# A change to a kernel

A Trainium2 kernel in Tile for eight cores. Each change is traced through the code before it is run; then its result is given, and at the end why.

## The inputs

From the reference program:

~~~python
D_MODEL = 1024
BATCH = 1
SEQ = 1024
DEPTH = 2
CHUNK = 64
Q_BLOCK = 128
RMS_EPS = 1e-6
ROPE_BASE = 10000.0
RET_HEADS = 8
RET_QK_DIM = D_MODEL // RET_HEADS
RET_V_DIM = 2 * RET_QK_DIM
RET_QK_WIDTH = RET_HEADS * RET_QK_DIM
RET_WIDTH = RET_HEADS * RET_V_DIM
RET_IN = 2 * RET_QK_WIDTH + 2 * RET_WIDTH
MLA_HEADS = 8
MLA_NOPE = 128
MLA_ROPE = 64
MLA_V = 128
MLA_WIDTH = MLA_HEADS * MLA_V
Q_LORA = 384
KV_LORA = 256
MLA_IN = Q_LORA + MLA_WIDTH
kernel_name = 'yoco_retention_mla_sandwich'
_drawn_inputs = setup_float32
def setup_float32(seed: int = 0) -> dict:
    key = jax.random.key(0)
    ks = jax.random.split(key, 20)
    n_a = DEPTH // 2
    n_b = DEPTH - n_a
    f32 = jnp.float32
    def w(k, shape, fan_in):
        return jax.random.normal(k, shape, f32) * (fan_in ** -0.5)
    def gain(k, shape):
        return 1.0 + 0.02 * jax.random.normal(k, shape, f32)
    return {
        'x': jax.random.normal(ks[0], (BATCH, SEQ, D_MODEL), f32),
        'g_pre_a': gain(ks[1], (n_a, D_MODEL)),
        'w_in_a': w(ks[2], (n_a, D_MODEL, RET_IN), D_MODEL),
        'gn_gain_a': gain(ks[3], (n_a, RET_WIDTH)),
        'w_out_a': w(ks[4], (n_a, RET_WIDTH, D_MODEL), RET_WIDTH),
        'g_post_a': gain(ks[5], (n_a, D_MODEL)),
        'g_kv': gain(ks[6], (D_MODEL,)),
        'w_kv_a': w(ks[7], (D_MODEL, KV_LORA + MLA_ROPE), D_MODEL),
        'g_kv_lat': gain(ks[8], (KV_LORA,)),
        'w_uk': w(ks[9], (KV_LORA, MLA_HEADS * MLA_NOPE), KV_LORA),
        'w_uv': w(ks[10], (KV_LORA, MLA_WIDTH), KV_LORA),
        'g_pre_b': gain(ks[11], (n_b, D_MODEL)),
        'w_in_b': w(ks[12], (n_b, D_MODEL, MLA_IN), D_MODEL),
        'g_q_lat': gain(ks[13], (n_b, Q_LORA)),
        'w_uq': w(ks[14], (n_b, Q_LORA, MLA_HEADS * (MLA_NOPE + MLA_ROPE)), Q_LORA),
        'w_out_b': w(ks[15], (n_b, MLA_WIDTH, D_MODEL), MLA_WIDTH),
        'g_post_b': gain(ks[16], (n_b, D_MODEL)),
    }
def setup_float32(seed=0):
    import zlib
    import numpy as np
    out = dict(_drawn_inputs(seed))
    spreads = {}
    factors = {'gn_gain_a': 3.107,
     'g_post_a': 2.823,
     'g_kv': 3.754,
     'g_kv_lat': 3.33,
     'g_pre_b': 3.41,
     'g_q_lat': 5.023,
     'g_post_b': 4.973}
    for name, (base, spread) in spreads.items():
        noise = np.random.default_rng([zlib.crc32(name.encode()), seed]).standard_normal(out[name].shape)
        drawn = base * np.exp(spread * noise) if base else spread * noise
        out[name] = __import__('jax').numpy.asarray(drawn.astype(out[name].dtype))
    for name, factor in factors.items():
        out[name] = (out[name] * factor).astype(out[name].dtype)
    return out
def setup_inputs():
    return {k: jnp.asarray(v).astype(jnp.bfloat16) for k, v in setup_float32(0).items()}
~~~

## The kernel

This version passes the check below. Parts that the changes do not touch are left out, as marked.

~~~python
import numpy as np
import ml_dtypes
import concourse.bass as bass
from concourse import mybir
from concourse.kernels.custom_comms.mesh import (
    tile_mesh_alltoall_device,
)
from concourse.libnrt import (
    PhysicalAddress,
    get_dma_mask_from_physical,
    logical_to_physical_core_id,
)
F32 = mybir.dt.float32
BF = mybir.dt.bfloat16
F16 = mybir.dt.float16
# ... lines 16 to 22 left out
def _tables():
    S, P = 1024, 128
# ... lines 25 to 29 left out
    qs = np.exp(log_g[:, None] * loc[None])[:, :, None]
# ... lines 31 to 39 left out
    qt = np.concatenate([cos, cos, -sin, sin], 1).reshape(8, P, 128).transpose(0, 2, 1)
    percore = np.concatenate([qs, ks, g128, pad, dm, kcs, qt], 2).astype(np.float32)
    inv = 10000.0 ** (-np.arange(64, dtype=np.float64) / 64)
    ang = pos[:, None] * inv[None]
    rt = np.stack([np.cos(ang), np.sin(ang)], 1).reshape(8, P, 2, 64).transpose(1, 0, 2, 3)
    rt = np.ascontiguousarray(rt).astype(np.float16)
    ident = np.eye(P)
    msk = np.where((m // 64 < n // 64), -1e30, 0.0)
    cst = np.concatenate([ident, msk], 1).astype(ml_dtypes.bfloat16)
    return percore, rt, cst, ident.astype(np.float16)
def gather0(tc, dsts, srcs):
    def phys(lg, node):
        return logical_to_physical_core_id(lg, node, trn_type="TRN2")
    route = get_dma_mask_from_physical
    with tc.collective(replica_groups=GROUPS, shared_outs=[d[:] for d in dsts], sems=len(dsts)) as cc:
        for arm in tc.SwitchCoreId([mybir.EngineType.Pool], n=256):
            rank = arm.logical % 8
            node = arm.node_id_4 & 1
            base = arm.logical - rank
            if rank:
                to = phys(base, node)
                pa = PhysicalAddress.from_phys(to)
                for d, s, sem in zip(dsts, srcs, cc.sems):
                    cc.remote_dma(d[:, rank - 1], s, remote_sem=sem, pid=pa.pnc, routing_id=pa.rid,
                                  dma_engine_mask=route(arm.pa.phys, to))
            else:
                cc.wait_entry_barrier(synchronizes=[d[:] for d in dsts])
                n = sum(bin(route(phys(base + r, node), arm.pa.phys)).count("1") for r in range(1, 8))
                for d, sem in zip(dsts, cc.sems):
                    cc.wait_inc(sem, n, acquire=[d[:]])
def kernel(tc, ins, outs):
    nc = tc.nc
    out = outs[0]
    percore, rt, cst, id16 = _tables()
    NPC = percore.shape[2]
    d_pc = nc.inline_tensor(percore, name="percore_tab")
    d_rt = nc.inline_tensor(rt, name="ret_rope_tab")
    d_cst = nc.inline_tensor(cst, name="ident_mask_tab")
    d_id = nc.inline_tensor(id16, name="ident_half_tab")
    pid = nc.sync.partition_id()
    pida = nc.scalar.partition_id()
    wp_cm = tc.sbuf_pool(name="w", bufs=1)
    ap_cm = tc.sbuf_pool(name="act", bufs=2)
    sp_cm = tc.sbuf_pool(name="small", bufs=4)
    xp_cm = tc.sbuf_pool(name="xp", bufs=1)
    wp, ap_, sp, xp = wp_cm.__enter__(), ap_cm.__enter__(), sp_cm.__enter__(), xp_cm.__enter__()
    x2 = ins["x"][0]
    wia = ins["w_in_a"][0]
    xo = wp.tile([128, 1024], BF, name="xo")
    xs = [wp.tile([128, 1024], BF, name=f"x{j}", tag=f"x{j}") for j in range(8)]
    cstt = wp.tile([128, 256], BF, name="cstt")
    ident, mask = cstt[:, 0:128], cstt[:, 128:256]
    idh = wp.tile([128, 128], F16, name="idh")
# ... lines 93 to 122 stand in the diff
    gkv = wp.tile([128, 8], BF, name="gkv")
    gpb = wp.tile([128, 8], BF, name="gpb")
    gql = wp.tile([128, 3], BF, name="gql")
    gkl = wp.tile([128, 2], BF, name="gkl")
    gpoa = wp.tile([128, 1024], BF, name="gpoa")
    gpob = wp.tile([128, 1024], BF, name="gpob")
    with nc.allow_non_contiguous_dma(reason="gains by partition"):
        nc.sync.dma_start(out=gng[:], in_=ins["gn_gain_a"][0][bass.ds(pid * 256, 256)].rearrange("(k p) -> p k", p=128))
    with nc.allow_non_contiguous_dma(reason="gains by partition"):
        nc.sync.dma_start(out=gkv[:], in_=ins["g_kv"].rearrange("(k p) -> p k", p=128))
        nc.sync.dma_start(out=gpb[:], in_=ins["g_pre_b"][0].rearrange("(k p) -> p k", p=128))
    wka = wp.tile([128, 8, 320], BF, name="wka")
    nc.sync.dma_start(out=wka[:], in_=ins["w_kv_a"].rearrange("(k p) c -> p k c", p=128))
    wib3 = ins["w_in_b"][0].rearrange("(k p) c -> p k c", p=128)
    wibq = wp.tile([128, 8, 384], BF, name="wibq")
    nc.sync.dma_start(out=wibq[:], in_=wib3[:, :, 0:384])
    wuq = wp.tile([128, 3, 8, 192], BF, name="wuq")
    nc.sync.dma_start(out=wuq[:], in_=ins["w_uq"][0].rearrange("(k p) (h c) -> p k h c", p=128, h=8))
    woa = [xp.tile([128, 4, 1024], BF, name=f"woa{k}") for k in range(4)]
    for k in range(4):
        nc.sync.dma_start(out=woa[k][:], in_=ins["w_out_a"][0][k * 512:(k + 1) * 512, :].rearrange("(k p) c -> p k c", p=128))
    with nc.allow_non_contiguous_dma(reason="gains by partition"):
        nc.sync.dma_start(out=gql[:], in_=ins["g_q_lat"][0].rearrange("(k p) -> p k", p=128))
        nc.sync.dma_start(out=gkl[:], in_=ins["g_kv_lat"].rearrange("(k p) -> p k", p=128))
    nc.sync.dma_start(out=gpoa[:], in_=ins["g_post_a"][0:1, :].to_broadcast([128, 1024]))
# ... lines 148 to 158 stand in the diff
            t = wp.tile([128, 1024], BF, name=f"wob{h}", tag=f"x{h}")
            d = nc.sync.dma_start(out=t[:], in_=ins["w_out_b"][0][h * 128:(h + 1) * 128, :])
            hold(d, after)
            wob.append(t)
        d = nc.sync.dma_start(out=gpob[:], in_=ins["g_post_b"][0:1, :].to_broadcast([128, 1024]))
        hold(d, after)
    def hold(d, after):
        tc.add_manual_dep(d.ins, after.ins.name, mybir.DependencyInfo(mybir.DependencyClass.Sync, mybir.DependencyReason.DATA), reason="load after exchange")
# ... lines 167 to 173 stand in the diff
    rh8 = wp.tile([128, 8], F32, name="rh8")
    ss8 = wp.tile([128, 8], F32, name="ss8")
    ms8 = wp.tile([128, 8], F32, name="ms8")
    ms4 = wp.tile([128, 8], F32, name="ms4")
    def stats(j0, j1):
        c = slice(j0, j1)
        for j in range(j0, j1):
            junk = ap_.tile([128, 1024], BF, name="junk", bufs=1)
            nc.scalar.activation(out=junk[:], in_=xs[j][:], func=ACT.Square, accum_out=ss8[:, j:j + 1])
        nc.vector.tensor_scalar(out=ms8[:, c], in0=ss8[:, c], scalar1=1.0 / 1024, scalar2=EPS, op0=ALU.mult, op1=ALU.add)
        nc.gpsimd.tensor_tensor(out=r8[:, c], in0=ms8[:, c], in1=neghalf[:, c], op=ALU.pow)
        nc.vector.tensor_scalar(out=sq8[:, c], in0=r8[:, c], scalar1=pc[:, 0:1], scalar2=None, op0=ALU.mult)
        nc.vector.tensor_scalar(out=sk8[:, c], in0=r8[:, c], scalar1=pc[:, 1:2], scalar2=None, op0=ALU.mult)
        nc.vector.tensor_scalar(out=ms4[:, c], in0=ms8[:, c], scalar1=4.0, scalar2=None, op0=ALU.mult)
        nc.vector.tensor_scalar(out=rh8[:, c], in0=r8[:, c], scalar1=0.5, scalar2=None, op0=ALU.mult)
    ysend = wp.tile([128, 8, 256], F16, name="ysend")
    yin = wp.tile([128, 8, 256], F16, name="yin")
    ps_cm = tc.psum_pool(name="ps", bufs=1)
    pp = ps_cm.__enter__()
    BUFS = {"A": 2, "B": 1, "C": 2, "D": 1, "E": 1, "F": 1}
    def bank(shape, dt, name, tag):
        return pp.tile(shape, dt, name=name, tag=tag, bufs=BUFS[tag])
    if True:
        xT, pqk, pvg, ev, Rs = {}, {}, {}, {}, {}
        def transposes(j):
            p = bank([128, 8, 128], BF, "xTp", "C")
            for k in range(8):
                nc.tensor.transpose(p[:, k, :], xs[j][:, k * 128:(k + 1) * 128], ident)
# ... lines 202 to 214 stand in the diff
            nc.scalar.activation(out=qk[:, 1].rearrange("p a b -> p (a b)"), in_=pqk[j][:, 128:256], func=ACT.Copy, scale=sk8[:, j:j + 1])
            v = ap_.tile([128, 256], F16, name="v", bufs=4)
            nc.scalar.activation(out=v[:], in_=pvg[j][:, 0:256], func=ACT.Copy, scale=r8[:, j:j + 1])
            th = ap_.tile([128, 256], F16, name="th")
            nc.scalar.activation(out=th[:], in_=pvg[j][:, 256:512], func=ACT.Tanh, scale=rh8[:, j:j + 1])
            u = ap_.tile([128, 256], F32, name="u", bufs=4)
            nc.vector.scalar_tensor_tensor(out=u[:], in0=th[:], scalar=1.0, in1=pvg[j][:, 256:512], op0=ALU.add, op1=ALU.mult)
            t1 = ap_.tile([128, 2, 2, 64], F16, name="t1")
            t2 = ap_.tile([128, 2, 2, 64], F16, name="t2")
            qr = ap_.tile([128, 2, 2, 64], F16, name="qr", bufs=4)
            cosb = rtt[:, j, 0:1, :].to_broadcast([128, 4, 64])
            sinb = rtt[:, j, 1:2, :].to_broadcast([128, 4, 64])
            f4 = "p a b c -> p (a b) c"
            nc.vector.tensor_tensor(out=t1[:].rearrange(f4), in0=qk[:].rearrange(f4), in1=cosb, op=ALU.mult)
            nc.vector.tensor_tensor(out=t2[:].rearrange(f4), in0=qk[:].rearrange(f4), in1=sinb, op=ALU.mult)
            nc.vector.tensor_tensor(out=qr[:, :, 0], in0=t1[:, :, 0], in1=t2[:, :, 1], op=ALU.subtract)
            nc.vector.tensor_tensor(out=qr[:, :, 1], in0=t1[:, :, 1], in1=t2[:, :, 0], op=ALU.add)
            ev[j] = (v, u, qr)
        ph = {}
        def phase1(j):
            v, u, qr = ev[j]
            qkTp = bank([128, 2, 128], F16, "qkTp", "C")
            for a in range(2):
                nc.tensor.transpose(qkTp[:, a, :], qr[:, a].rearrange("p a b -> p (a b)"), idh[:])
            qkT = ap_.tile([128, 2, 128], F16, name="qkT")
            nc.scalar.copy(out=qkT[:], in_=qkTp[:])
            ph[j] = qkT
        def phase1b(j):
            v, u, qr = ev[j]
            qkT = ph[j]
            sT = bank([128, 128], F32, "sT", "D")
            nc.tensor.matmul(sT[:], lhsT=qkT[:, 1, :], rhs=qkT[:, 0, :], start=True, stop=True)
            if j < 7:
                R = bank([128, 256], F32, "R", "F")
                if j > 0:
                    nc.tensor.matmul(R[:], lhsT=idh[:], rhs=Rs[j][:], start=True, stop=False)
                nc.tensor.matmul(R[:], lhsT=qr[:, 1].rearrange("p a b -> p (a b)"), rhs=v[:], start=(j == 0), stop=True)
                Rs[j + 1] = ap_.tile([128, 256], F16, name="Rsb")
                nc.scalar.activation(out=Rs[j + 1][:], in_=R[:], func=ACT.Copy, scale=pc[:, 2:3])
            PT = ap_.tile([128, 128], F16, name="PT")
            nc.vector.tensor_tensor(out=PT[:], in0=sT[:], in1=pc[:, 8:136], op=ALU.mult)
            ph[j] = (qkT, PT)
        def phase2(j):
            v, u, qr = ev[j]
            qkT, PT = ph[j]
            O = bank([128, 256], F32, "O", "E")
            if j > 0:
                nc.tensor.matmul(O[:], lhsT=qkT[:, 0, :], rhs=Rs[j][:], start=True, stop=False)
            nc.tensor.matmul(O[:], lhsT=PT[:], rhs=v[:], start=(j == 0), stop=True)
            st = sp.tile([128, 6], F32, name="st")
            nc.vector.bn_stats(out=st[:], in_=O[:])
            mv = sp.tile([128, 2], F32, name="mv")
            nc.vector.bn_aggr(out=mv[:], in_=st[:])
# ... lines 268 to 274 stand in the diff
        def phase3(j):
            z1, rs = ph[j]
            z = ap_.tile([128, 256], F16, name="z")
            nc.scalar.activation(out=z[:], in_=z1[:], func=ACT.Copy, scale=rs[:])
            yTp = bank([128, 2, 128], F16, "yTp", "C")
# ... lines 280 to 352 stand in the diff
        for qd in range(4):
            c = slice(qd * 256, (qd + 1) * 256)
            py = bank([128, 256], F32, "py", "AABD"[qd])
            mm(py, c)
            tt = ap_.tile([128, 256], F16, name="tt", bufs=4)
            nc.vector.tensor_tensor(out=tt[:], in0=py[:], in1=gain[:, c], op=ALU.mult)
            jk = ap_.tile([128, 512], BF, name="jk")
            nc.scalar.activation(out=jk[:, 0:256], in_=py[:], func=ACT.Square, accum_out=s4[:, 0, qd:qd + 1])
            t.append(tt)
            if each is not None:
                each(qd, c, tt, s4)
        return t, s4
    def y_scale(ssum, tag):
        m2 = sp.tile([128, 1], F32, name="m2" + tag)
        nc.vector.tensor_scalar(out=m2[:], in0=ssum, scalar1=1.0 / 1024, scalar2=EPS, op0=ALU.mult, op1=ALU.add)
        r2 = sp.tile([128, 1], F32, name="r" + tag)
        rsqrt(r2[:], m2[:])
        return r2
    def residual(t, r2, res, dst):
        for qd in range(4):
            c = slice(qd * 256, (qd + 1) * 256)
            nc.vector.scalar_tensor_tensor(out=dst[:, c], in0=t[qd][:], scalar=r2[:], in1=res[:, c], op0=ALU.mult, op1=ALU.add)
    def mm_a(py, c):
        for kt in range(16):
            mm = nc.tensor.matmul(py[:], lhsT=yin[:, kt // 2, (kt % 2) * 128:(kt % 2 + 1) * 128],
                                  rhs=woa[kt // 4][:, kt % 4, c], start=(kt == 0), stop=(kt == 15))
            if not wob:
                later_loads(mm)
    plq = bank([128, 384], F32, "plq", "E")
    plk = bank([128, 320], F32, "plk", "F")
    def lat_part(qd, c, tt, s4):
        p = bank([128, 2, 128], F16, "tTp", "C")
# ... lines 385 to 394 stand in the diff
        nc.vector.scalar_tensor_tensor(out=jv[:], in0=tt[:], scalar=2.0, in1=xo[:, c], op0=ALU.mult, op1=ALU.mult, accum_out=s4[:, 2, qd:qd + 1])
    t, s4 = quarters(mm_a, gpoa, "a", lat_part)
    s1 = sp.tile([128, 3], F32, name="s1a")
    nc.vector.reduce_sum(out=s1[:, 0:1], in_=s4[:, 0, :], axis=AX.X)
    r2 = y_scale(s1[:, 0:1], "a")
    nc.vector.reduce_sum(out=s1[:, 1:3], in_=s4[:, 1:3, :], axis=AX.X)
    e1 = sp.tile([128, 1], F32, name="e1")
    nc.vector.scalar_tensor_tensor(out=e1[:], in0=s1[:, 1:2], scalar=r2[:], in1=s1[:, 2:3], op0=ALU.mult, op1=ALU.add)
    lk = ap_.tile([128, 320], F16, name="lk", bufs=1)
    lq = ap_.tile([128, 384], F16, name="lq", bufs=1)
    nc.vector.scalar_tensor_tensor(out=lk[:], in0=plk[:], scalar=r2[:], in1=ak[:], op0=ALU.mult, op1=ALU.add)
    nc.vector.scalar_tensor_tensor(out=lq[:], in0=plq[:], scalar=r2[:], in1=aq[:], op0=ALU.mult, op1=ALU.add)
    e2 = sp.tile([128, 1], F32, name="e2")
    nc.vector.scalar_tensor_tensor(out=e2[:], in0=e1[:], scalar=r2[:], in1=sx[:], op0=ALU.mult, op1=ALU.add)
    m1 = sp.tile([128, 1], F32, name="m1")
    nc.vector.tensor_scalar(out=m1[:], in0=e2[:], scalar1=1.0 / 1024, scalar2=EPS, op0=ALU.mult, op1=ALU.add)
# ... lines 411 to 421 stand in the diff
        vv = sp.tile([128, 1], F32, name="v" + tag)
        nc.vector.scalar_tensor_tensor(out=vv[:], in0=s2[:], scalar=1.0 / n, in1=em[:], op0=ALU.mult, op1=ALU.add)
# ... lines 424 to 439 stand in the diff
    lp_cm = tc.sbuf_pool(name="lp", bufs=1, reuse_waits="tile")
    lp = lp_cm.__enter__()
    u2 = lp.tile([128, 8, 128], F16, name="u2")
    kvs = lp.tile([128, 8, 3, 128], F16, name="kvs")
    kvi = lp.tile([128, 8, 3, 128], F16, name="kvi")
    qsd = lp.tile([128, 8, 2, 128], F16, name="qsd")
# ... lines 446 to 461 stand in the diff
        for h in range(4):
            for a in range(2):
                nc.tensor.matmul(pk[:, h, :], lhsT=wuk[a][:, (hf * 4 + h) * 128:(hf * 4 + h + 1) * 128], rhs=lat[:, a, :], start=(a == 0), stop=(a == 1))
        nc.vector.tensor_tensor(out=kvs[:, h4, 0, :], in0=pk[:], in1=rbk[:].unsqueeze(1).to_broadcast([128, 4, 128]), op=ALU.mult)
        pv = bank([128, 4, 128], F32, "pv", "BD"[hf])
# ... lines 467 to 493 stand in the diff
        hnp = bank([128, 4, 128], F32, "hnp", "BD"[hf])
        for k in range(4):
            kk = hf * 4 + k
            nc.tensor.matmul(hnp[:, k, :], lhsT=h1[:, kk * 128:(kk + 1) * 128], rhs=dr1[:], start=True, stop=True)
# ... lines 498 to 512 stand in the diff
    def scores(j):
        nonlocal nb
        blocks = []
# ... lines 516 to 522 stand in the diff
            nc.tensor.matmul(sc[:, 0:e - b, :], lhsT=qi[:, j, 1, :], rhs=kvi[:, b:e, 2, :], start=False, stop=not last)
            if last:
                nc.tensor.matmul(sc[:, j - b, :], lhsT=ident, rhs=mask, start=False, stop=True)
            nc.vector.reduce_max(out=m2[:, b // 4:b // 4 + 1], in_=sc[:, 0:e - b, :], axis=AX.XY)
            blocks.append((b, e, sc))
        nm = sp.tile([128, 1], F32, name="nm")
        if len(blocks) == 2:
            nc.vector.tensor_scalar(out=nm[:], in0=m2[:, 0:1], scalar1=m2[:, 1:2], scalar2=-SC, op0=ALU.max, op1=ALU.mult)
        else:
            nc.vector.tensor_scalar(out=nm[:], in0=m2[:, 0:1], scalar1=-SC, scalar2=None, op0=ALU.mult)
        sct[j] = (blocks, nm)
    def softmax(j):
        blocks, nm = sct[j]
        sm = sp.tile([128, 2], F32, name="sm")
        Pt = ap_.tile([128, 8, 128], F16, name="Pt", bufs=3)
        for b, e, sc in blocks:
            nc.scalar.activation(out=Pt[:, b:e, :], in_=sc[:, 0:e - b, :], func=ACT.Exp, scale=SC, bias=nm[:], accum_out=sm[:, b // 4:b // 4 + 1])
        ri = sp.tile([128, 1], F32, name="ri")
        if len(blocks) == 2:
            s1 = sp.tile([128, 1], F32, name="s1")
            nc.vector.tensor_tensor(out=s1[:], in0=sm[:, 0:1], in1=sm[:, 1:2], op=ALU.add)
            nc.vector.reciprocal(out=ri[:], in_=s1[:])
# ... lines 545 to 567 stand in the diff
    softmax(order[0])
    for n, j in enumerate(order):
        if n + 2 < 8:
            scores(order[n + 2])
# ... lines 572 to 581 stand in the diff
    t, s4 = quarters(mm_b, gpob, "z")
# ... lines 583 to 592 stand in the diff
~~~

## The check

Each version is built for the chip and then run in the instruction-level simulator with its race detector on. The run must end, and the outputs must be finite and agree with the reference within bounds. A version can fail by a data race, a semaphore race, a deadlock, NaN or inf, wrong values, a read of memory that it has not written, or a refusal by the build. The simulator fills memory that was never written with NaN and refuses most reads of bytes that still belong to an earlier tile. Tile gives a tile its slot at its first write; tiles of one tag take their slots in the order in which the code first writes them, while other ready work may be reordered; a deadlock over slots is found when the kernel is built.

## Change 1, to the kernel above

~~~diff
--- before.py
+++ after.py
@@ -93,30 +93,27 @@
     pc = wp.tile([128, NPC], F32, name="pc")
     rtt = wp.tile([128, 8, 2, 64], F16, name="rtt")
     gpa = wp.tile([128, 8], BF, name="gpa")
-    wraw = [wp.tile([128, 2, 768], BF, name=f"wraw{k}", tag=f"wr{k}") for k in range(4)]
-    def load_win(k):
-        for a in range(2):
-            rows = wia[k * 256 + a * 128:k * 256 + (a + 1) * 128, :]
-            for eng, p_, lo, nb, b0, c in ((nc.sync, pid, 0, 6, 0, 128), (nc.scalar, pida, 256, 3, 1, 256)):
-                eng.dma_start(
-                    out=wraw[k][:, a, lo:lo + 2 * c].rearrange("p (b c) -> p b c", b=2),
-                    in_=rows.rearrange("p (b c) -> p b c", b=nb)[:, b0:b0 + 2, bass.ds(p_ * c, c)])
+    wraw = [wp.tile([128, 4, 768], BF, name=f"wraw{k}", tag=f"wr{k}") for k in range(2)]
+    def load_win(hf):
+        rows = wia[hf * 512:(hf + 1) * 512, :].rearrange("(k p) c -> p k c", p=128)
+        for eng, p_, lo, src, c in ((nc.sync, pid, 256, 2048, 256), (nc.scalar, pida, 512, 4096, 256),
+                                    (nc.sync, pid, 0, 0, 128), (nc.scalar, pida, 128, 1024, 128)):
+            eng.dma_start(out=wraw[hf][:, :, lo:lo + c], in_=rows[:, :, src:src + 8 * c][:, :, bass.ds(p_ * c, c)])
     def load_x(j):
         nc.sync.dma_start(out=xs[j][:], in_=x2[j * 128:(j + 1) * 128, :])
     nc.sync.dma_start(out=cstt[:], in_=d_cst[:, :])
     load_x(0)
-    load_x(1)
     with nc.allow_non_contiguous_dma(reason="gains by partition"):
         nc.scalar.dma_start(out=gpa[:], in_=ins["g_pre_a"][0].rearrange("(k p) -> p k", p=128))
     load_win(0)
+    load_x(1)
     load_win(1)
-    nc.scalar.dma_start(out=idh[:], in_=d_id[:, :])
-    nc.scalar.dma_start(out=pc[:], in_=d_pc[bass.ds(pida, 1)].squeeze(0))
     load_x(2)
-    load_win(2)
-    load_win(3)
-    nc.scalar.dma_start(out=rtt[:], in_=d_rt[:, :, :, :])
-    for j in range(3, 8):
+    load_x(3)
+    nc.sync.dma_start(out=idh[:], in_=d_id[:, :])
+    nc.sync.dma_start(out=pc[:], in_=d_pc[bass.ds(pid, 1)].squeeze(0))
+    nc.sync.dma_start(out=rtt[:], in_=d_rt[:, :, :, :])
+    for j in range(4, 8):
         load_x(j)
     nc.sync.dma_start(out=xo[:], in_=x2[bass.ds(pid * 128, 128), :])
     gng = wp.tile([128, 2], BF, name="gng")
@@ -148,11 +145,10 @@
     wibg = wp.tile([128, 8, 1024], BF, name="wibg")
     wuk, wuv, wob = [], [], []
     def late_loads():
-        for nm, lst, base in (("w_uk", wuk, 0), ("w_uv", wuv, 2)):
-            for a in range(2):
-                t = wp.tile([128, 1024], BF, name=f"{nm}{a}", tag=f"wr{base + a}")
-                nc.sync.dma_start(out=t[:], in_=ins[nm][a * 128:(a + 1) * 128, :])
-                lst.append(t)
+        for nm, lst, base in (("w_uk", wuk, 0), ("w_uv", wuv, 1)):
+            t = wp.tile([128, 2, 1024], BF, name=nm, tag=f"wr{base}")
+            nc.sync.dma_start(out=t[:], in_=ins[nm].rearrange("(a p) c -> p a c", p=128))
+            lst.extend([t[:, 0, :], t[:, 1, :]])
         nc.sync.dma_start(out=wibg[:], in_=wib3[:, :, 384:1408])
     def later_loads(after):
         for h in range(8):
@@ -167,7 +163,7 @@
     neghalf = wp.tile([128, 8], F32, name="neghalf")
     nc.gpsimd.memset(neghalf[:], -0.5)
     def rsqrt(o, i):
-        nc.gpsimd.tensor_tensor(out=o, in0=i, in1=neghalf[:, 0:1], op=ALU.pow)
+        return nc.gpsimd.tensor_tensor(out=o, in0=i, in1=neghalf[:, 0:1], op=ALU.pow)
     r8 = wp.tile([128, 8], F32, name="r8")
     sq8 = wp.tile([128, 8], F32, name="sq8")
     sk8 = wp.tile([128, 8], F32, name="sk8")
@@ -202,13 +198,13 @@
             xT[j] = xp.tile([128, 8, 128], F16, name=f"xT{j % 4}", tag=f"xT{j % 4}")
             nc.vector.tensor_tensor(out=xT[j][:], in0=p[:], in1=gpa[:].unsqueeze(2).to_broadcast([128, 8, 128]), op=ALU.mult)
         def alloc(j):
-            pqk[j] = bank([128, 256], F32, "pqk", "E" if j == 1 else "B")
-            pvg[j] = bank([128, 512], F32, "pvg", "A")
+            pqk[j] = bank([128, 256], F32, "pqk", {1: "E", 2: "D"}.get(j, "B"))
+            pvg[j] = bank([128, 512], F32, "pvg", "F" if j == 2 else "A")
         def project(j, k, part):
             if part == 0:
-                nc.tensor.matmul(pqk[j][:], lhsT=xT[j][:, k, :], rhs=wraw[k // 2][:, k % 2, 0:256], start=(k == 0), stop=(k == 7))
+                nc.tensor.matmul(pqk[j][:], lhsT=xT[j][:, k, :], rhs=wraw[k // 4][:, k % 4, 0:256], start=(k == 0), stop=(k == 7))
             else:
-                nc.tensor.matmul(pvg[j][:], lhsT=xT[j][:, k, :], rhs=wraw[k // 2][:, k % 2, 256:768], start=(k == 0), stop=(k == 7))
+                nc.tensor.matmul(pvg[j][:], lhsT=xT[j][:, k, :], rhs=wraw[k // 4][:, k % 4, 256:768], start=(k == 0), stop=(k == 7))
         def evac(j):
             qk = ap_.tile([128, 2, 2, 64], F16, name="qk")
             nc.scalar.activation(out=qk[:, 0].rearrange("p a b -> p (a b)"), in_=pqk[j][:, 0:128], func=ACT.Copy, scale=sq8[:, j:j + 1])
@@ -268,7 +264,11 @@
             ve = sp.tile([128, 1], F32, name="ve")
             nc.vector.tensor_scalar(out=ve[:], in0=mv[:, 1:2], scalar1=EPS, scalar2=ms4[:, j:j + 1], op0=ALU.add, op1=ALU.mult)
             rs = sp.tile([128, 1], F32, name="rs")
-            rsqrt(rs[:], ve[:])
+            pw = rsqrt(rs[:], ve[:])
+            for i in range(3 * j, min(16, 3 * j + 3)):
+                w_, g_ = ((wka, gkv), (wibq, gpb))[i // 8]
+                k = i % 8
+                hold(nc.gpsimd.tensor_scalar(out=w_[:].bitcast(F16)[:, k, :], in0=w_[:, k, :], scalar1=g_[:, k:k + 1], scalar2=None, op0=ALU.mult), pw)
             z1 = ap_.tile([128, 256], F32, name="z1")
             nc.vector.scalar_tensor_tensor(out=z1[:], in0=O[:], scalar=mv[:, 0:1], in1=u[:], op0=ALU.subtract, op1=ALU.mult)
             ph[j] = (z1, rs)
@@ -280,73 +280,79 @@
             for a in range(2):
                 nc.tensor.transpose(yTp[:, a, :], z[:, a * 128:(a + 1) * 128], idh[:])
             nc.vector.tensor_tensor(out=ysend[:, j, :].rearrange("p (a n) -> p a n", a=2), in0=yTp[:], in1=gng[:].unsqueeze(2).to_broadcast([128, 2, 128]), op=ALU.mult)
+        wla, wlb = wka[:].bitcast(F16), wibq[:].bitcast(F16)
+        aq = xp.tile([128, 384], F32, name="aq")
+        ak = xp.tile([128, 320], F32, name="ak")
+        sx = sp.tile([128, 1], F32, name="sx")
+        def x_part():
+            xoT = xp.tile([128, 8, 128], BF, name="xoT", tag="xT0")
+            p = bank([128, 8, 128], BF, "xoTp", "C")
+            for k in range(8):
+                nc.tensor.transpose(p[:, k, :], xo[:, k * 128:(k + 1) * 128], ident)
+            nc.scalar.copy(out=xoT[:], in_=p[:])
+            for n, wl, acc in ((320, wla, ak), (384, wlb, aq)):
+                pa_ = bank([128, n], F32, "pa", "A")
+                for k in range(8):
+                    nc.tensor.matmul(pa_[:], lhsT=xoT[:, k, :], rhs=wl[:, k, :], start=(k == 0), stop=(k == 7))
+                nc.scalar.copy(out=acc[:], in_=pa_[:])
+            junk = ap_.tile([128, 1024], BF, name="junk", bufs=1)
+            nc.scalar.activation(out=junk[:], in_=xo[:], func=ACT.Square, accum_out=sx[:])
         wqr = wp.tile([128, 3, 8, 128], BF, name="wqr")
-        transposes(0)
-        transposes(1)
-        stats(0, 2)
-        alloc(0)
-        alloc(1)
-        for k in range(8):
-            for j in range(2):
-                project(j, k, 1)
-                project(j, k, 0)
-        transposes(2)
-        stats(2, 4)
+        def proj(j, half, parts=(1, 0)):
+            for part in parts:
+                for k in range(4 * half, 4 * half + 4):
+                    project(j, k, part)
+        for j in range(3):
+            transposes(j)
+            alloc(j)
+            proj(j, 0)
+        stats(0, 3)
+        for j in range(3):
+            proj(j, 1)
         transposes(3)
         evac(0)
+        phase1(0)
+        stats(3, 5)
+        evac(1)
+        evac(2)
         for j in range(8):
-            phase1(j)
-            if j + 1 < 8:
-                evac(j + 1)
-            first, second = (0, 1) if j + 2 == 7 else (1, 0)
-            if j + 2 < 8:
-                alloc(j + 2)
+            n = j + 3
+            if n < 8:
+                alloc(n)
                 for k in range(8):
-                    project(j + 2, k, first)
+                    project(n, k, 1)
             phase1b(j)
-            if j + 2 < 8:
+            if n < 8:
                 for k in range(8):
-                    project(j + 2, k, second)
+                    project(n, k, 0)
+            if j < 7:
+                phase1(j + 1)
             phase2(j)
+            if n + 1 < 8:
+                transposes(n + 1)
             if j > 0:
                 phase3(j - 1)
-            if j + 4 < 8:
-                transposes(j + 4)
+            if n < 8:
+                evac(n)
             if j == 0:
-                stats(4, 6)
-            if j == 2:
-                stats(6, 8)
-            if j == 4:
+                stats(5, 8)
+            if j == 3:
                 late_loads()
                 for a in range(3):
                     nc.vector.tensor_copy(out=wqr[:, a, :, 0:64], in_=wuq[:, a, :, 128:192])
                     nc.vector.tensor_copy(out=wqr[:, a, :, 64:96], in_=wuq[:, a, :, 160:192])
                     nc.vector.tensor_copy(out=wqr[:, a, :, 96:128], in_=wuq[:, a, :, 128:160])
+            if j == 5:
+                x_part()
         phase3(7)
     tile_mesh_alltoall_device(tc, yin[:], ysend[:], replica_groups=GROUPS)
-    xTk, xTb, tTk, tTb = (xp.tile([128, 8, 128], F16, name=f"rT{i}", tag=f"xT{i}") for i in range(4))
-    aq = xp.tile([128, 384], F32, name="aq")
-    ak = xp.tile([128, 320], F32, name="ak")
-    sx = sp.tile([128, 1], F32, name="sx")
-    p = bank([128, 8, 128], BF, "xoTp", "C")
-    for k in range(8):
-        nc.tensor.transpose(p[:, k, :], xo[:, k * 128:(k + 1) * 128], ident)
-    for o_, g_ in ((xTk, gkv), (xTb, gpb)):
-        nc.vector.tensor_tensor(out=o_[:], in0=p[:], in1=g_[:].unsqueeze(2).to_broadcast([128, 8, 128]), op=ALU.mult)
-    for n, wl, xoT, acc, tag in ((320, wka, xTk, ak, "F"), (384, wibq, xTb, aq, "E")):
-        pa_ = bank([128, n], F32, "pa", tag)
-        for k in range(8):
-            nc.tensor.matmul(pa_[:], lhsT=xoT[:, k, :], rhs=wl[:, k, :], start=(k == 0), stop=(k == 7))
-        nc.scalar.copy(out=acc[:], in_=pa_[:])
-    junk = ap_.tile([128, 1024], BF, name="junk", bufs=1)
-    nc.scalar.activation(out=junk[:], in_=xo[:], func=ACT.Square, accum_out=sx[:])
     gf = wp.tile([128, 5], F32, name="gf")
     nc.vector.tensor_copy(out=gf[:, 0:3], in_=gql[:])
     nc.vector.tensor_copy(out=gf[:, 3:5], in_=gkl[:])
     ones = wp.tile([128, 128], F16, name="ones")
     nc.gpsimd.memset(ones[:], 1.0)
+    tT = xp.tile([128, 8, 128], F16, name="tT", tag="xT1")
     h1 = wp.tile([128, 1024], F16, name="h1")
-    dr1 = wp.tile([128, 128], F16, name="dr1")
     def quarters(mm, gain, tag, each=None):
         s4 = sp.tile([128, 3, 4], F32, name="s4" + tag)
         t = []
@@ -385,10 +391,10 @@
         for a in range(2):
             nc.tensor.transpose(p[:, a, :], tt[:, a * 128:(a + 1) * 128], idh[:])
         k2 = slice(2 * qd, 2 * qd + 2)
-        for o_, g_, pl, wl in ((tTk, gkv, plk, wka), (tTb, gpb, plq, wibq)):
-            nc.vector.tensor_tensor(out=o_[:, k2, :], in0=p[:], in1=g_[:, k2].unsqueeze(2).to_broadcast([128, 2, 128]), op=ALU.mult)
+        nc.vector.tensor_copy(out=tT[:, k2, :], in_=p[:])
+        for pl, wl in ((plk, wla), (plq, wlb)):
             for k in (2 * qd, 2 * qd + 1):
-                nc.tensor.matmul(pl[:], lhsT=o_[:, k, :], rhs=wl[:, k, :], start=(k == 0), stop=(k == 7))
+                nc.tensor.matmul(pl[:], lhsT=tT[:, k, :], rhs=wl[:, k, :], start=(k == 0), stop=(k == 7))
         jk = ap_.tile([128, 512], BF, name="jk")
         nc.scalar.activation(out=jk[:, 0:256], in_=tt[:], func=ACT.Square, accum_out=s4[:, 1, qd:qd + 1])
         jv = ap_.tile([128, 256], BF, name="jv")
@@ -411,11 +417,7 @@
     em = sp.tile([128, 1], F32, name="em")
     nc.vector.tensor_scalar(out=em[:], in0=m1[:], scalar1=EPS, scalar2=None, op0=ALU.mult)
     lat = wp.tile([128, 6, 128], F16, name="lat")
-    def latent(src, n, a0, g0, tag):
-        p = bank([128, n // 128, 128], F16, "p" + tag, "C")
-        for a in range(n // 128):
-            nc.tensor.transpose(p[:, a, :], src[:, a * 128:(a + 1) * 128], idh[:])
-        nc.vector.tensor_tensor(out=lat[:, a0:a0 + n // 128, :], in0=p[:], in1=gf[:, g0:g0 + n // 128].unsqueeze(2).to_broadcast([128, n // 128, 128]), op=ALU.mult)
+    def norm_scale(src, n, tag):
         jk = ap_.tile([128, 512], BF, name="jk")
         s2 = sp.tile([128, 1], F32, name="s" + tag)
         nc.scalar.activation(out=jk[:, 0:n], in_=src, func=ACT.Square, accum_out=s2[:])
@@ -424,16 +426,28 @@
         r = sp.tile([128, 1], F32, name="r" + tag)
         rsqrt(r[:], vv[:])
         return r
-    def spread(r, tag):
-        dg = ap_.tile([128, 128], F16, name="dg")
+    def diag(r, tag):
+        dg = ap_.tile([128, 128], F16, name="dg" + tag, bufs=1)
         nc.vector.tensor_scalar(out=dg[:], in0=idh[:], scalar1=r[:], scalar2=None, op0=ALU.mult)
-        p = bank([128, 128], F32, "rb", "C")
-        nc.tensor.matmul(p[:], lhsT=ones[:], rhs=dg[:], start=True, stop=True)
-        rb = ap_.tile([128, 128], F32, name="rb" + tag, bufs=1)
-        nc.scalar.copy(out=rb[:], in_=p[:])
-        return rb
-    rk = latent(lk[:, 0:256], 256, 0, 3, "k")
-    rq = latent(lq[:], 384, 3, 0, "q")
+        return dg
+    def transposed(src, n, a0, g0, tag, dg=None):
+        p = bank([128, n // 128, 128], F16 if dg is None else F32, "p" + tag, "C")
+        for a in range(n // 128):
+            if dg is None:
+                nc.tensor.transpose(p[:, a, :], src[:, a * 128:(a + 1) * 128], idh[:])
+            else:
+                nc.tensor.matmul(p[:, a, :], lhsT=src[:, a * 128:(a + 1) * 128], rhs=dg[:], start=True, stop=True)
+        nc.vector.tensor_tensor(out=lat[:, a0:a0 + n // 128, :], in0=p[:], in1=gf[:, g0:g0 + n // 128].unsqueeze(2).to_broadcast([128, n // 128, 128]), op=ALU.mult)
+    transposed(lk[:, 0:256], 256, 0, 3, "k")
+    rk = norm_scale(lk[:, 0:256], 256, "k")
+    kr = ap_.tile([128, 64], F16, name="kr")
+    a1 = ap_.tile([128, 64], F32, name="a1")
+    a2 = ap_.tile([128, 64], F32, name="a2")
+    nc.gpsimd.tensor_tensor(out=a1[:], in0=lk[:, 256:320], in1=pc[:, 136:200], op=ALU.mult)
+    nc.gpsimd.tensor_tensor(out=a2[:], in0=lk[:, 256:320], in1=pc[:, 200:264], op=ALU.mult)
+    rq = norm_scale(lq[:], 384, "q")
+    nc.gpsimd.tensor_tensor(out=kr[:, 0:32], in0=a1[:, 0:32], in1=a2[:, 32:64], op=ALU.subtract)
+    nc.gpsimd.tensor_tensor(out=kr[:, 32:64], in0=a1[:, 32:64], in1=a2[:, 0:32], op=ALU.add)
     r1 = sp.tile([128, 1], F32, name="r1")
     rsqrt(r1[:], m1[:])
     xp_cm.__exit__(None, None, None)
@@ -446,16 +460,10 @@
     qi = lp.tile([128, 8, 2, 128], F16, name="qi")
     os_ = lp.tile([128, 8, 128], F16, name="os_")
     oi = lp.tile([128, 8, 128], F16, name="oi")
-    every = [lp.tile([128, 7, 512], BF, name=f"every{i}") for i in range(2)]
-    rbk = spread(rk, "k")
-    kr = ap_.tile([128, 4, 32], F16, name="kr")
-    a1 = ap_.tile([128, 64], F32, name="a1")
-    a2 = ap_.tile([128, 64], F32, name="a2")
-    nc.vector.scalar_tensor_tensor(out=a1[:], in0=lk[:, 256:320], scalar=r1[:], in1=pc[:, 136:200], op0=ALU.mult, op1=ALU.mult)
-    nc.vector.scalar_tensor_tensor(out=a2[:], in0=lk[:, 256:320], scalar=r1[:], in1=pc[:, 200:264], op0=ALU.mult, op1=ALU.mult)
-    nc.vector.tensor_tensor(out=kr[:, 0, :], in0=a1[:, 0:32], in1=a2[:, 32:64], op=ALU.subtract)
-    nc.vector.tensor_tensor(out=kr[:, 1, :], in0=a1[:, 32:64], in1=a2[:, 0:32], op=ALU.add)
-    nc.vector.tensor_copy(out=kr[:, 2:4, :], in_=kr[:, 0:2, :])
+    every = [lp.tile([128, 7, 256], BF, name=f"every{i}") for i in range(4)]
+    dgk = diag(rk, "k")
+    rbk = bank([128, 128], F32, "rb", "C")
+    nc.tensor.matmul(rbk[:], lhsT=ones[:], rhs=dgk[:], start=True, stop=True)
     for hf in range(2):
         h4 = slice(hf * 4, hf * 4 + 4)
         pk = bank([128, 4, 128], F32, "pk", "A")
@@ -467,27 +475,29 @@
         for a in range(2):
             nc.tensor.matmul(pv[:], lhsT=lat[:, a, :], rhs=wuv[a][:, hf * 512:(hf + 1) * 512], start=(a == 0), stop=(a == 1))
         nc.scalar.activation(out=kvs[:, h4, 1, :], in_=pv[:], func=ACT.Copy, scale=rk[:])
-    krp = bank([128, 128], F16, "krp", "C")
-    nc.tensor.transpose(krp[:], kr[:].rearrange("p a b -> p (a b)"), idh[:])
+    dr1 = diag(r1, "1")
+    krp = bank([128, 128], F32, "krp", "C")
+    for a in range(2):
+        nc.tensor.matmul(krp[a * 64:(a + 1) * 64, :], lhsT=kr[:], rhs=dr1[:], start=True, stop=True)
     nc.scalar.copy(out=lat[:, 2, :], in_=krp[:])
     nc.vector.tensor_copy(out=kvs[:, :, 2, :], in_=lat[:, 2:3, :].to_broadcast([128, 8, 128]))
     tile_mesh_alltoall_device(tc, kvi[:].rearrange("p r a n -> p r (a n)"), kvs[:].rearrange("p r a n -> p r (a n)"), replica_groups=GROUPS)
-    rbq = spread(rq, "q")
-    qtb = ap_.tile([128, 128], F32, name="qtb", bufs=1)
-    nc.vector.tensor_tensor(out=qtb[:], in0=rbq[:], in1=pc[:, 264:392], op=ALU.mult)
+    transposed(lq[:], 384, 3, 0, "q", diag(rq, "q"))
     for hf in range(2):
         h4 = slice(hf * 4, hf * 4 + 4)
-        for slot, tag, wt, tab in ((1, "E", wqr, qtb), (0, "F", wuq, rbq)):
+        for slot, tag, wt in ((1, "EB"[hf], wqr), (0, "FD"[hf], wuq)):
             pq = bank([128, 4, 128], F32, "pq", tag)
             for h in range(4):
                 for a in range(3):
                     nc.tensor.matmul(pq[:, h, :], lhsT=wt[:, a, hf * 4 + h, 0:128], rhs=lat[:, 3 + a, :], start=(a == 0), stop=(a == 2))
-            ev_q = nc.vector.tensor_tensor(out=qsd[:, h4, slot, :], in0=pq[:], in1=tab[:].unsqueeze(1).to_broadcast([128, 4, 128]), op=ALU.mult)
+            if slot:
+                nc.vector.tensor_tensor(out=qsd[:, h4, 1, :], in0=pq[:], in1=pc[:, 264:392].unsqueeze(1).to_broadcast([128, 4, 128]), op=ALU.mult)
+            else:
+                ev_q = nc.scalar.copy(out=qsd[:, h4, 0, :], in_=pq[:])
     tile_mesh_alltoall_device(tc, qi[:].rearrange("p r a n -> p r (a n)"), qsd[:].rearrange("p r a n -> p r (a n)"), replica_groups=GROUPS)
     for e in every:
         hold(nc.gpsimd.memset(e[:], 0.0), ev_q)
     residual(t, r2, xo, h1)
-    nc.vector.tensor_scalar(out=dr1[:], in0=idh[:], scalar1=r1[:], scalar2=None, op0=ALU.mult)
     hn = wp.tile([128, 8, 128], F16, name="hn")
     for hf in range(2):
         k4 = slice(hf * 4, hf * 4 + 4)
@@ -498,15 +508,13 @@
         nc.vector.tensor_tensor(out=hn[:, k4], in0=hnp[:], in1=gpb[:, k4].unsqueeze(2).to_broadcast([128, 4, 128]), op=ALU.mult)
     def gate(hf):
         h4 = slice(hf * 4, hf * 4 + 4)
-        pg = bank([128, 4, 128], F32, "pg", "EF"[hf])
+        pg = bank([128, 4, 128], F32, "pg", "E")
         for h in range(4):
             for k in range(8):
                 nc.tensor.matmul(pg[:, h, :], lhsT=wibg[:, k, (hf * 4 + h) * 128:(hf * 4 + h + 1) * 128], rhs=hn[:, k, :], start=(k == 0), stop=(k == 7))
         th2 = ap_.tile([128, 4, 128], F16, name="th2")
         nc.scalar.activation(out=th2[:], in_=pg[:], func=ACT.Tanh, scale=0.5)
         nc.vector.scalar_tensor_tensor(out=u2[:, h4], in0=th2[:], scalar=1.0, in1=pg[:], op0=ALU.add, op1=ALU.mult)
-    gate(0)
-    gate(1)
     SC = 192.0 ** -0.5
     nb = 0
     sct, ptt = {}, {}
@@ -516,7 +524,7 @@
         m2 = sp.tile([128, 2], F32, name="mx2")
         for b in range(0, j + 1, 4):
             e = min(b + 4, j + 1)
-            sc = bank([128, 4, 128], F32, "sc", "ABADE"[nb % 5])
+            sc = bank([128, 4, 128], F32, "sc", "ABAD"[nb % 4])
             nb += 1
             last = e == j + 1
             nc.tensor.matmul(sc[:, 0:e - b, :], lhsT=qi[:, j, 0, :], rhs=kvi[:, b:e, 0, :], start=True, stop=False)
@@ -545,23 +553,23 @@
         else:
             nc.vector.reciprocal(out=ri[:], in_=sm[:, 0:1])
         dp = ap_.tile([128, 128], F16, name="dp")
-        nc.vector.tensor_scalar(out=dp[:], in0=idh[:], scalar1=ri[:], scalar2=0.5, op0=ALU.mult, op1=ALU.mult)
+        nc.gpsimd.tensor_scalar(out=dp[:], in0=idh[:], scalar1=ri[:], scalar2=0.5, op0=ALU.mult, op1=ALU.mult)
         ptt[j] = (blocks, Pt, dp)
     def values(j):
         blocks, Pt, dp = ptt[j]
         PTs = ap_.tile([128, 8, 128], F16, name="PTs")
         for b, e, _ in blocks:
-            ptp = bank([128, 4, 128], F32, "ptp", "C")
+            ptp = bank([128, 4, 128], F16, "ptp", "C")
             for i in range(b, e):
-                nc.tensor.matmul(ptp[:, i - b, :], lhsT=Pt[:, i, :], rhs=dp[:], start=True, stop=True)
-            if b == 0:
-                nc.vector.tensor_copy(out=PTs[:, b:e], in_=ptp[:, 0:e - b])
-            else:
-                nc.scalar.copy(out=PTs[:, b:e], in_=ptp[:, 0:e - b])
-        oT = bank([128, 128], F32, "oT", "F")
+                nc.tensor.transpose(ptp[:, i - b, :], Pt[:, i, :], idh[:])
+            nc.vector.tensor_copy(out=PTs[:, b:e], in_=ptp[:, 0:e - b])
+        oT = bank([128, 2, 128], F32, "oT", "F")
+        nc.tensor.matmul(oT[:, 1, :], lhsT=ones[:], rhs=dp[:], start=True, stop=True)
         for i in range(j + 1):
-            nc.tensor.matmul(oT[:], lhsT=kvi[:, i, 1, :], rhs=PTs[:, i, :], start=(i == 0), stop=(i == j))
-        nc.scalar.copy(out=os_[:, j, :], in_=oT[:])
+            nc.tensor.matmul(oT[:, 0, :], lhsT=kvi[:, i, 1, :], rhs=PTs[:, i, :], start=(i == 0), stop=(i == j))
+        rb = ap_.tile([128, 128], F32, name="rbv")
+        nc.scalar.copy(out=rb[:], in_=oT[:, 1, :])
+        nc.vector.tensor_tensor(out=os_[:, j, :], in0=oT[:, 0, :], in1=rb[:], op=ALU.mult)
     order = [3, 7, 6, 5, 4, 2, 1, 0]
     scores(order[0])
     scores(order[1])
@@ -572,10 +580,14 @@
         if n + 1 < 8:
             softmax(order[n + 1])
         values(j)
+        if n in (1, 3):
+            gate(n // 2)
     tile_mesh_alltoall_device(tc, oi[:], os_[:], replica_groups=GROUPS)
     res = wp.tile([128, 1024], BF, name="res")
     yT = ap_.tile([128, 8, 128], F16, name="yT", bufs=1)
-    nc.vector.tensor_tensor(out=yT[:], in0=oi[:], in1=u2[:], op=ALU.mult)
+    for hf in range(2):
+        h4 = slice(hf * 4, hf * 4 + 4)
+        nc.vector.tensor_tensor(out=yT[:, h4], in0=oi[:, h4], in1=u2[:, h4], op=ALU.mult)
     def mm_b(py, c):
         for h in range(8):
             nc.tensor.matmul(py[:], lhsT=yT[:, h, :], rhs=wob[h][:, c], start=(h == 0), stop=(h == 7))
@@ -583,10 +595,10 @@
     s1 = sp.tile([128, 1], F32, name="s1z")
     nc.vector.reduce_sum(out=s1[:], in_=s4[:, 0, :], axis=AX.X)
     residual(t, y_scale(s1[:], "z"), h1, res)
-    gather0(tc, every, [res[:, 0:512], res[:, 512:1024]])
-    for hf in range(2):
-        hc = slice(hf * 512, (hf + 1) * 512)
-        nc.sync.dma_start(out=out[0][0:128, hc], in_=res[:, hc])
-        nc.sync.dma_start(out=out[0][128:1024, hc].rearrange("(r p) f -> p r f", p=128), in_=every[hf][:])
+    qs = [slice(qd * 256, (qd + 1) * 256) for qd in range(4)]
+    gather0(tc, every, [res[:, c] for c in qs])
+    nc.sync.dma_start(out=out[0][0:128, :], in_=res[:])
+    for qd, c in enumerate(qs):
+        nc.sync.dma_start(out=out[0][128:1024, c].rearrange("(r p) f -> p r f", p=128), in_=every[qd][:])
     for cm in (ps_cm, lp_cm, sp_cm, ap_cm, wp_cm):
         cm.__exit__(None, None, None)
~~~

### Trace

1. The diff, in order.
 - `wraw`: 4 tiles `[128,2,768]` become 2 of `[128,4,768]`, tags wr0 and wr1; `load_win` and load order change.
 - `late_loads`: two `[128,2,1024]` tiles on wr0 and wr1. `rsqrt` returns its instruction.
 - `alloc`: j=2 takes D and F. `project` uses k // 4.
 - `phase2`: Pool scales `wka` and `wibq` in place as F16.
 - `x_part` moves into the loop (C, A, xT0); prologue and loop are three deep.
 - `lat_part`: one `tT` on xT1.
 - `transposed`, `diag`, `norm_scale` replace `latent` and `spread`.
 - `every`: 4×`[128,7,256]`. `rbk` is now a bank on C.
 - `krp` by two matmuls; q scaled before projection; `pq` on E, F, B, D.
 - `gate` on E, later; scores on "ABAD".
 - `values`: transposes, plus an `oT` second column block and `rb`.
 - The final gather goes in quarters.

2. Weight load. Half 0 fills columns 256:512 from 2048, 512:768 from 4096, 0:128 from 0 and 128:256 from 1024, with 4 row blocks each. All 768 columns of a=0..3 are written, and `wraw[k // 4][:, k % 4, ...]` at k=7 reads tile 1 block 3. Closed.

3. Does `late_loads` at j=3 deadlock, when project(7) still reads wr0 and wr1 at j=4? The DMA waits for the release of `wraw`, hence for project(7). project(7) needs xT[7] (x loads are earlier on the sync queue) and banks freed by evac(4) and evac(5). None waits on `wuk` or on the sync queue after it, so no cycle forms. The slot is 6144 bytes and the new tile takes 4096.

4. Loop banks. Prologue: pqk B, E, D; pvg A, A, F. evac(0..2) frees all of them before the loop's first trip. At j=0: alloc(3) takes B and A from block 0, sT takes D, R takes F, O takes E. At j=1: pqk[4] takes B after evac(3), which closes j=0; pvg[4] takes A from pvg[1]. At j=4: alloc(7) takes B after evac(6). C passes among xTp, qkTp and yTp, and at j=5 xoTp, each read out by one following instruction.

5. SBUF rotation. `v`, `u`, `qr` have 4 buffers: evac(4) at j=1 needs block 0, whose last readers are in phase2(0). `qkT` has 2: phase1(j+1) comes before phase2(j), and phase1(j+2) after it. `Rsb` has 2: phase1b(j+2) reuses Rs[j+1], last read in phase2(j+1). xT0 at transposes(4) follows project(0); `xoT` follows project(4). No cycle.

6. Are the in-place weights complete before `x_part`? i runs 0..2 at j=0, 9..11 at j=3 and only 15 at j=5. `x_part` runs after phase2(5), so all 8 blocks of both tiles are fp16 by then. Each output element covers exactly its own input's two bytes. The scalar is a bf16 `[P,1]` on Pool; the Trainium skill states own-dtype scalars for the Vector engine and does not say for Pool, so a little doubt stays. `hold` is defined before the calls.

7. `x_part` banks: xoTp on C; two `pa_` on A, whose earlier holders pvg[6] and pvg[7] are read by evac at j=3 and j=4. `aq`, `ak`, `sx` are written before `lk` and `lq` read them. The lat path multiplies unscaled `tT` by scaled weights, the same algebra as before.

8. Latent section. `transposed(lq, ..., diag(rq))` fills 3×128 fp32, 1536 bytes, in one bank; each matmul both starts and stops, so a cleared bit loses no sum. It equals lq^T times diag(rq), so dropping `rbq` from the q evacuations keeps the value. `krp` outputs go to partitions 0:64 and 64:128, separate quadrants, each written whole. `kr` is unscaled and `dr1` supplies r1. Closed.

9. `rbk`. The old helper ended with `nc.scalar.copy(out=rb[:], in_=p[:])` and returned SBUF. Now `rbk = bank([128, 128], F32, "rb", "C")`, and the matmul leaves the broadcast in PSUM. The unchanged reader is `nc.vector.tensor_tensor(out=kvs[:, h4, 0, :], in0=pk[:], in1=rbk[:].unsqueeze(1)...)`, where `pk` is also a bank, tag A. Is that legal? The Trainium skill's PSUM page says a Vector instruction may take at most one tensor input from PSUM; given two, the second reads as zeros with no error. `rbk` is a broadcast tensor, not a pointer scalar, so the exemption does not apply. For hf=0 and hf=1 alike `kvs[:, :, 0, :]` would become 0. The exchange then carries zeros into `kvi[:, b:e, 0, :]`, and the first matmul in `scores` contributes nothing. Only the rotary part and the mask remain: softmax stays finite, with wrong weights.

10. Other two-tensor Vector reads: `values` copies `oT[:, 1, :]` to `rb` in SBUF before multiplying by `oT[:, 0, :]`; `pq` multiplies `pc`, SBUF; `gate` has `th2` in SBUF and `pg` in PSUM; `lk` adds `ak`, SBUF. Step 9 is the only pair.

11. Attention. Score banks: nb0 A, nb1 B, nb2 A, nb3 D, nb4 A. nb4 needs nb0, freed by softmax(3) before the loop; at n=1, nb5 B and nb6 A follow softmax(7). `gate` on E waits for the earlier `pq`, and gate(1) for the `pg` of gate(0). The `oT` blocks are disjoint columns whose groups are opened one after the other. `dp` is 0.5·ri on the diagonal, so ones^T·dp broadcasts it to every partition, one value per token column. Closed.

12. Gather: four destinations and four semaphores; rank r sends each `[128,256]` quarter to `d[:, rank - 1]`. The memsets precede it through the tile dependency. `every` totals 4×3584 = 14336 bytes, unchanged; `rbk`, `rbq` and `qtb` leave SBUF while `rbv` and `dg` tiles enter, so space hardly moves.

13. Forecast. The certain fault on every schedule is the double PSUM read in the `kvs` multiply: by the cited rule the scaled keys vanish and outputs are finite but wrong. A refusal by the build is the nearest alternative; no cited page states that the builder checks Vector inputs for it. A simulator that reads both banks normally would let it pass. Slots, ordering and initialisation closed.

Verdict before the run: it gives wrong values (chance of passing: 30 in 100).

### Result

The version was refused by the build.

~~~text
AssertionError: tensor_tensor: in0 and in1 cannot both be in PSUM; an instruction reads at most one non-scalar input from PSUM (copy one to SBUF first)
~~~

## Why change 1 failed

Another version passed the same check. Against the failing version:

~~~diff
--- before.py
+++ after.py
@@ -462,8 +462,10 @@
     oi = lp.tile([128, 8, 128], F16, name="oi")
     every = [lp.tile([128, 7, 256], BF, name=f"every{i}") for i in range(4)]
     dgk = diag(rk, "k")
-    rbk = bank([128, 128], F32, "rb", "C")
-    nc.tensor.matmul(rbk[:], lhsT=ones[:], rhs=dgk[:], start=True, stop=True)
+    rbp = bank([128, 128], F32, "rb", "C")
+    nc.tensor.matmul(rbp[:], lhsT=ones[:], rhs=dgk[:], start=True, stop=True)
+    rbk = ap_.tile([128, 128], F32, name="rbk", bufs=1)
+    nc.scalar.copy(out=rbk[:], in_=rbp[:])
     for hf in range(2):
         h4 = slice(hf * 4, hf * 4 + 4)
         pk = bank([128, 4, 128], F32, "pk", "A")
~~~

The change removes `spread`, which ended with `nc.scalar.copy(out=rb[:], in_=p[:])` and returned an SBUF tile. In its place stand `rbk = bank([128, 128], F32, "rb", "C")` and a matmul of `ones` with `dgk`, so `rbk` names a PSUM tile. The multiply that uses it was left unchanged: `nc.vector.tensor_tensor(out=kvs[:, h4, 0, :], in0=pk[:], in1=rbk[:].unsqueeze(1).to_broadcast([128, 4, 128]), op=ALU.mult)`. Its other input `pk` is a bank too, on tag A. Both tensor inputs are therefore in PSUM at the first trip, hf=0, and the builder's assertion fires when that instruction is created.

The deciding rule is in the message: a `tensor_tensor` may not have `in0` and `in1` both in PSUM. The Trainium skill's page "PSUM — Partial Sum Buffer" gives the same limit of one PSUM tensor input for a VectorE instruction. The message does not print the operand names, but the repair below differs only in where `rbk` lies and passes, so this is the pair; it is also the only such pair in the printed lines.

The repair calls the bank `rbp` and adds `rbk = ap_.tile(...)` with `nc.scalar.copy(out=rbk[:], in_=rbp[:])`. The multiply then reads one input from PSUM and one from SBUF, which removes the cause. In the passing kernel before the change, the copy inside `spread` protected the same multiply.

On a chip. The build refuses this version, so no program exists and nothing reaches a chip.

The trace in hindsight. Step 9 found the right instruction and quoted the right rule, but drew the wrong first failure. It went from "the second reads as zeros with no error" straight to finite wrong values, assuming that the build would accept the operands. That skill sentence describes what the hardware does with such an instruction, and does not say what a builder admits. Step 13 named a refusal as the nearest alternative and set it aside because no cited page states a builder check. An operand rule broken by fixed placements, one pool tile on tag A and one on tag C, can be tested when the instruction is created, so a refusal comes ahead of any value; the check's own list of failures includes "a refusal by the build".

Step 3 says that the weight DMA waits for project(7) at j=4, and that agrees with `n = j + 3`. Step 12's total of 14336 bytes for `every` is right for both versions. Step 3 is wrong on the banks that project(7) needs: `pqk[7]` takes B only after evac(6), as step 4 says, and `pvg[7]` takes A after evac(5), so evac(4) is not the one that counts. Both evacuations are written before `alloc(7)` and neither waits on `wuk`, so the finding of no cycle stands. Two slips change nothing: in step 4, `stats(5, 8)` and not evac(3) closes j=0, and in step 7, `sx` is read by `e2`, not by `lk` or `lq`.

To carry over. When a change drops a PSUM-to-SBUF copy and keeps the name, check the memory of both tensor inputs of every unchanged Vector reader; if both are now PSUM tiles, forecast a build refusal before wrong values.
